# A change to a kernel

A Trainium2 kernel in Tile. Each change is traced through the code before it is run; then its result is given, and at the end why.

## The inputs

From the reference program:

~~~python
D_MODEL = 2048
BATCH = 1
SEQ = 256
DEPTH = 1
MIX_WIDTH = D_MODEL
ATTN_WIDTH = MIX_WIDTH // 2
CONV_WIDTH = MIX_WIDTH - ATTN_WIDTH
DIFF_HEAD_DIM = 64
DIFF_V_DIM = 2 * DIFF_HEAD_DIM
N_DIFF_HEADS = ATTN_WIDTH // DIFF_V_DIM
IN_COLS = 3 * ATTN_WIDTH + 2 * CONV_WIDTH
CONV_KERNEL = 31
D_FF = 5632
ROPE_THETA = 10000.0
Q_BLOCK = 128
RMS_EPS = 1e-6
LN_EPS = 1e-5
FFN_RESIDUAL_WEIGHT = 0.5
N_MOD = 9
POS_OFFSET_MAX = 1024
kernel_name = 'hybrid_diffattn_conformer_macaron_block'
_drawn_inputs = setup_inputs
def setup_inputs(seed: int = 0) -> dict:
    key = jax.random.key(seed)
    ks = jax.random.split(key, 32)
    f32 = jnp.float32
    D, F, L = D_MODEL, D_FF, DEPTH
    def nrm(k, shape, s):
        return jax.random.normal(k, shape, f32) * s
    gate_offset = jnp.repeat(jnp.tile(jnp.array([0.0, 0.0, 1.0], f32), 3), D)
    positions = (jnp.arange(SEQ, dtype=jnp.int32)[None, :]
                 + jax.random.randint(ks[2], (BATCH, 1), 0, POS_OFFSET_MAX, dtype=jnp.int32))
    return {
        'x': nrm(ks[0], (BATCH, SEQ, D), 1.0),
        'c': nrm(ks[1], (BATCH, D), 1.0),
        'positions': positions,
        'w_ada': nrm(ks[3], (L, D, N_MOD * D), 0.1 * D ** -0.5),
        'b_ada': nrm(ks[4], (L, N_MOD * D), 0.02) + gate_offset,
        'ffn1_norm': 1.0 + nrm(ks[5], (L, D), 0.02),
        'ffn1_w_gu': nrm(ks[6], (L, D, 2 * F), D ** -0.5),
        'ffn1_w_down': nrm(ks[7], (L, F, D), F ** -0.5),
        'mix_norm': 1.0 + nrm(ks[8], (L, D), 0.02),
        'w_in': nrm(ks[9], (L, D, IN_COLS), D ** -0.5),
        'q_norm': 1.0 + nrm(ks[10], (L, DIFF_HEAD_DIM), 0.02),
        'k_norm': 1.0 + nrm(ks[11], (L, DIFF_HEAD_DIM), 0.02),
        'lambda_q1': nrm(ks[12], (L, DIFF_HEAD_DIM), 0.1),
        'lambda_k1': nrm(ks[13], (L, DIFF_HEAD_DIM), 0.1),
        'lambda_q2': nrm(ks[14], (L, DIFF_HEAD_DIM), 0.1),
        'lambda_k2': nrm(ks[15], (L, DIFF_HEAD_DIM), 0.1),
        'subln': 1.0 + nrm(ks[16], (L, DIFF_V_DIM), 0.02),
        'conv_w': nrm(ks[17], (L, CONV_KERNEL, CONV_WIDTH), CONV_KERNEL ** -0.5),
        'conv_b': nrm(ks[18], (L, CONV_WIDTH), 0.02),
        'conv_ln_g': 1.0 + nrm(ks[19], (L, CONV_WIDTH), 0.02),
        'conv_ln_b': nrm(ks[20], (L, CONV_WIDTH), 0.02),
        'w_out': nrm(ks[21], (L, MIX_WIDTH, D), MIX_WIDTH ** -0.5),
        'ffn2_norm': 1.0 + nrm(ks[22], (L, D), 0.02),
        'ffn2_w_gu': nrm(ks[23], (L, D, 2 * F), D ** -0.5),
        'ffn2_w_down': nrm(ks[24], (L, F, D), F ** -0.5),
    }
def setup_inputs(seed=0):
    import zlib
    import numpy as np
    out = dict(_drawn_inputs(seed))
    spreads = {}
    factors = {'ffn1_norm': 5.569,
     'mix_norm': 3.45,
     'q_norm': 6.116,
     'k_norm': 6.576,
     'lambda_q2': 200.0,
     'subln': 155.055,
     'conv_b': 14.206,
     'conv_ln_g': 179.092,
     'conv_ln_b': 186.564,
     'ffn2_norm': 29.802,
     'lambda_q1': 3.284}
    for name, (base, spread) in spreads.items():
        noise = np.random.default_rng([zlib.crc32(name.encode()), seed]).standard_normal(out[name].shape)
        drawn = base * np.exp(spread * noise) if base else spread * noise
        out[name] = __import__('jax').numpy.asarray(drawn.astype(out[name].dtype))
    for name, factor in factors.items():
        out[name] = (out[name] * factor).astype(out[name].dtype)
    return out
~~~

## The kernel

This version passes the check below.

~~~python
from collections import deque
from contextlib import ExitStack, nullcontext
import numpy as np
import concourse.bass as bass
import concourse.tile as tile
from concourse import mybir
from concourse._compat import with_exitstack
F32 = mybir.dt.float32
F32R = mybir.dt.float32r
BF16 = mybir.dt.bfloat16
I32 = mybir.dt.int32
AF = mybir.ActivationFunctionType
ALU = mybir.AluOpType
AX = mybir.AxisListType
P = 128
D = 2048
S = 256
NT = 2
KT = 16
F = 5632
NCH = 22
NFT = 44
H = 8
DH = 64
CK = 31
UNITS = 3
ADA_OUT = 0.8
PRE = 3
DVE_COLS = 4
TAPS = 7
RMS_EPS = 1e-6
LN_EPS = 1e-5
LAM_INIT = 0.8 - 0.6 * float(np.exp(-0.3 * 0))
NEG = -1e30
_COLS = {}
def _cols():
    pos = 0
    for name, n in (("bada", 144), ("n1", 16), ("nm", 16), ("n2", 16), ("convw", 8 * CK), ("convb", 8),
                    ("lng", 8), ("lnb", 8), ("subln", 1), ("qn", DH), ("kn", DH), ("lam", 4 * DH),
                    ("inv", 32), ("ident", P), ("mask", P)):
        _COLS[name] = (pos, n)
        pos += n
    return pos
NCOLS = _cols()
@with_exitstack
def block_kernel(ctx: ExitStack, tc: tile.TileContext, x_in, c_in, pos_in, w_ada, small, w_gu1, w_dn1,
                 w_in, w_out, w_gu2, w_dn2, out):
    nc = tc.nc
    const = ctx.enter_context(tc.tile_pool(name="const", bufs=1))
    blkp = ctx.enter_context(tc.tile_pool(name="blkp", bufs=32))
    rawp = ctx.enter_context(tc.tile_pool(name="rawp", bufs=4))
    whp = ctx.enter_context(tc.tile_pool(name="whp", bufs=4))
    wlp = ctx.enter_context(tc.tile_pool(name="wlp", bufs=4))
    tmpp = ctx.enter_context(tc.tile_pool(name="tmpp", bufs=6))
    smp = ctx.enter_context(tc.tile_pool(name="smp", bufs=8))
    dramp = ctx.enter_context(tc.tile_pool(name="dramp", bufs=1, space=bass.MemoryType.DRAM))
    accp = ctx.enter_context(tc.tile_pool(name="accp", bufs=6, space=bass.MemoryType.PSUM))
    tpp = ctx.enter_context(tc.tile_pool(name="tpp", bufs=2, space=bass.MemoryType.PSUM))
    uid = [0]
    def nm(s):
        uid[0] += 1
        return f"{s}_{uid[0]}"
    def blk(shape, dtype=F32):
        return blkp.tile(shape, dtype, tag="blk", name=nm("blk"))
    def tmp(shape, dtype=F32):
        return tmpp.tile(shape, dtype, tag="tmp", name=nm("tmp"))
    def sm(shape, tag="sm"):
        return smp.tile(shape, F32, tag=tag, name=nm(tag))
    def acc_tile(shape=(P, 512)):
        return accp.tile(list(shape), F32, tag="acc", name=nm("acc"))
    def tp_tile(shape=(P, 512)):
        return tpp.tile(list(shape), F32, tag="tp", name=nm("tp"))
    c_bc = const.tile([P, D], F32, name="c_bc")
    c_row = [blk([1, 1024]) for _ in range(2)]
    ones_r = tmp([1, P])
    nc.gpsimd.memset(ones_r, 1.0)
    for i in range(2):
        nc.sync.dma_start(out=c_row[i], in_=c_in[:, i * 1024:(i + 1) * 1024])
        for j in range(2):
            pc = acc_tile()
            nc.tensor.matmul(pc, ones_r, c_row[i][:, j * 512:(j + 1) * 512], start=True, stop=True)
            o = (2 * i + j) * 512
            nc.scalar.activation(out=c_bc[:, o:o + 512], in_=pc, func=AF.Silu)
    cst = const.tile([P, NCOLS], F32, name="cst")
    pos_i = const.tile([P, NT], I32, name="pos_i")
    def col(name):
        p0, n = _COLS[name]
        return cst[:, p0:p0 + n]
    ident = col("ident")
    identb = const.tile([P, P], BF16, name="identb")
    maskb = const.tile([P, P], BF16, name="maskb")
    half = const.tile([P, 8], F32, name="half")
    nc.gpsimd.memset(half, -0.5)
    def rstd_of(ss, n, count, eps):
        nc.vector.tensor_scalar(out=ss, in0=ss, scalar1=1.0 / count, scalar2=eps, op0=ALU.mult, op1=ALU.add)
        nc.gpsimd.tensor_tensor(out=ss, in0=ss, in1=half[:, :n], op=ALU.pow)
    bg = deque()
    def fill(n):
        while n > 0 and bg:
            bg.popleft()()
            n -= 1
    def drain():
        while bg:
            bg.popleft()()
    ada_cols = {}
    def ada(j):
        g = j // 8
        if j % 8 == 0:
            ada_cols[g] = const.tile([P, 8], F32, name=f"ada{g}")
        raw = rawp.tile([P, D], F32, tag="raw", name=nm("raw"))
        nc.sync.dma_start(out=raw, in_=w_ada[j])
        nc.vector.tensor_tensor_reduce(out=raw, in0=raw, in1=c_bc, scale=1.0, scalar=0.0, op0=ALU.mult,
                                       op1=ALU.add, accum_out=ada_cols[g][:, j % 8:j % 8 + 1])
        if j % 2 == 1:
            p0, o = _COLS["bada"][0] + j - 1, j % 8 - 1
            nc.vector.tensor_add(out=ada_cols[g][:, o:o + 2], in0=ada_cols[g][:, o:o + 2], in1=cst[:, p0:p0 + 2])
    ada_next = [0]
    credit = [0.0]
    def ada_until(j):
        while ada_next[0] < j:
            ada(ada_next[0])
            ada_next[0] += 1
    def ada_share(r, limit):
        credit[0] += r
        while credit[0] >= 1.0:
            credit[0] -= 1.0
            if ada_next[0] < limit:
                ada(ada_next[0])
                ada_next[0] += 1
    mods = {}
    scales = const.tile([P, 3 * KT], F32, name="scales")
    def modulation(base, k, norm):
        if (base, k) not in mods:
            j = base + 2 * k
            a = ada_cols[j // 8]
            G = scales[:, base // 3 + k:base // 3 + k + 1]
            nc.vector.scalar_tensor_tensor(out=G, in0=a[:, j % 8:j % 8 + 1], scalar=1.0, in1=col(norm)[:, k:k + 1],
                                           op0=ALU.add, op1=ALU.mult)
            mods[base, k] = (G, a[:, j % 8 + 1:j % 8 + 2])
        return mods[base, k]
    def gate(base, scale):
        g = sm([P, KT], "gate")
        for i in range(2):
            nc.vector.tensor_scalar(out=g[:, 8 * i:8 * i + 8], in0=ada_cols[base // 8 + i], scalar1=scale,
                                    scalar2=None, op0=ALU.mult)
        tp = tp_tile()
        nc.tensor.transpose(tp[:KT, :P], g, ident)
        row = tmp([KT, P])
        nc.scalar.copy(out=row, in_=tp[:KT, :P])
        line = dramp.tile([KT, P], F32, name=nm("gate_line"))
        nc.sync.dma_start(out=line, in_=row)
        res = []
        for pr in range(2):
            b = blk([P, 2, 512])
            src = line[8 * pr:8 * pr + 8, :].rearrange("k p -> (k p)").partition_broadcast(P)
            nc.sync.dma_start(out=b.rearrange("p a b -> p (a b)"), in_=src)
            res += [b[:, 0, :], b[:, 1, :]]
        return res
    def w_tile(src, held=False):
        raw = rawp.tile([P, 4, 512], F32, tag="raw", name=nm("raw"))
        nc.sync.dma_start(out=raw, in_=src.rearrange("p (k n) -> p k n", k=4))
        parts = []
        for h in range(2):
            hi = blk([P, 2, 512], F32R) if held else whp.tile([P, 2, 512], F32R, tag="whi", name=nm("whi"))
            nc.scalar.copy(out=hi, in_=raw[:, 2 * h:2 * h + 2, :])
            lo = blk([P, 2, 512], F32R) if held else wlp.tile([P, 2, 512], F32R, tag="wlo", name=nm("wlo"))
            nc.vector.tensor_sub(out=lo, in0=raw[:, 2 * h:2 * h + 2, :], in1=hi.bitcast(F32))
            parts.append((hi, lo))
        return lambda j: (parts[j // 2][0][:, j % 2, :], parts[j // 2][1][:, j % 2, :])
    def mm3(acc, a, w, start, stop):
        ah, al = a
        wh, wl = w
        nc.tensor.matmul(acc, ah, wh, start=start, stop=False)
        nc.tensor.matmul(acc, ah, wl, start=False, stop=False)
        nc.tensor.matmul(acc, al, wh, start=False, stop=stop)
    def mm_tile(accs, w, act, k0, start, stop, ts=(0, 1)):
        for j in range(4):
            for t in ts:
                mm3(accs[t], act(k0 + j, t), w(j), start and j == 0, stop and j == 3)
    def split_from_psum(tp, hi, lo):
        nc.scalar.copy(out=hi, in_=tp)
        nc.vector.tensor_sub(out=lo, in0=tp, in1=hi.bitcast(F32))
    x = []
    def square_sum(n, t, dst, vec=False):
        q = tmp([P, 512])
        if vec:
            nc.vector.tensor_tensor_reduce(out=q, in0=x[n][:, t, :], in1=x[n][:, t, :], scale=1.0, scalar=0.0,
                                           op0=ALU.mult, op1=ALU.add, accum_out=dst[:, t, n:n + 1])
            return
        nc.scalar.activation(out=q, in_=x[n][:, t, :], func=AF.Square, accum_out=dst[:, t, n:n + 1])
    class Norm:
        def __init__(self, base, norm, ss_, dve_cols=2):
            self.base, self.norm, self.ss, self.dve_cols = base, norm, ss_, dve_cols
            self.r = [None] * NT
            self.hh, self.hl = [None] * 4, [None] * 4
            self.done = set()
        def rstd(self, t):
            r = sm([P, 1], "rstd")
            nc.vector.tensor_reduce(out=r, in_=self.ss[:, t, :], axis=AX.X, op=ALU.add)
            rstd_of(r, 1, D, RMS_EPS)
            self.r[t] = r
        def begin(self, kb, t, vec):
            if self.r[t] is None:
                self.rstd(t)
            if self.hh[kb] is None:
                self.hh[kb], self.hl[kb] = blk([P, 4, S], F32R), blk([P, 4, S], F32R)
            xn = tmp([P, 512])
            if vec:
                nc.vector.tensor_scalar(out=xn, in0=x[kb][:, t, :], scalar1=self.r[t], scalar2=None, op0=ALU.mult)
            else:
                nc.scalar.activation(out=xn, in_=x[kb][:, t, :], func=AF.Identity, scale=self.r[t])
            tp = tp_tile((P, 4, P))
            for j in range(4):
                nc.tensor.transpose(tp[:, j, :], xn[:, j * P:(j + 1) * P], ident)
            return tp, tmp([P, 4, P])
        def tile(self, st_, kb, t, j):
            tp, hf = st_
            G, SH = modulation(self.base, 4 * kb + j, self.norm)
            hi = self.hh[kb][:, j, t * P:(t + 1) * P]
            nc.vector.tensor_scalar(out=hf[:, j, :], in0=tp[:, j, :], scalar1=G, scalar2=SH, op0=ALU.mult,
                                    op1=ALU.add)
            nc.scalar.copy(out=hi, in_=hf[:, j, :])
            self.last = nc.vector.tensor_sub(out=self.hl[kb][:, j, t * P:(t + 1) * P], in0=hf[:, j, :],
                                             in1=hi.bitcast(F32))
        def piece(self, kb, t, fine=False):
            if (kb, t) in self.done:
                return
            self.done.add((kb, t))
            st_ = self.begin(kb, t, fine)
            if fine:
                for j in range(4):
                    self.tile(st_, kb, t, j)
                return
            tp, hf = st_
            hi = self.hh[kb][:, :, t * P:(t + 1) * P]
            lo = self.hl[kb][:, :, t * P:(t + 1) * P]
            for j in range(4):
                G, SH = modulation(self.base, 4 * kb + j, self.norm)
                if j < self.dve_cols:
                    nc.vector.tensor_scalar(out=hf[:, j, :], in0=tp[:, j, :], scalar1=G, scalar2=SH, op0=ALU.mult,
                                            op1=ALU.add)
                else:
                    nc.scalar.activation(out=hf[:, j, :], in_=tp[:, j, :], func=AF.Identity, scale=G, bias=SH)
            nc.scalar.copy(out=hi, in_=hf)
            nc.vector.tensor_sub(out=lo, in0=hf, in1=hi.bitcast(F32))
        def act(self, k, t):
            sl_ = (slice(None), k % 4, slice(t * P, (t + 1) * P))
            return self.hh[k // 4][sl_], self.hl[k // 4][sl_]
    HOLD = 3
    HOLD_DN = 2
    def ffn(st, w_gu, w_dn, gate_base, ada_a, ada_b, nxt, n_a2):
        base = st.base
        act = st.act
        parts = [None] * NCH
        last_part = [None]
        def stage_a(c, w, accs, ts):
            mm_tile(accs, w, act, 0, True, True, ts)
            if parts[c] is None:
                parts[c] = blk([P, NT, 512])
            for t in ts:
                last_part[0] = nc.scalar.copy(out=parts[c][:, t, :], in_=accs[t])
        def pieces(after=None):
            for kb in range(1, 4 if after else 3):
                if ada_next[0] >= base + 8 * kb + 8:
                    with tc.issue_after(after.ins) if after else nullcontext():
                        for t in range(NT):
                            st.piece(kb, t)
        if not st.done:
            sts = [st.begin(0, t, True) for t in range(NT)]
            accs, ws = [[acc_tile() for _ in range(NT)] for _ in range(3)], []
            for j in range(4):
                ada_until(base + 2 * j + 2)
                if j < 3:
                    ws.append(w_tile(w_gu[j, 0], True))
                for t in range(NT):
                    st.done.add((0, t))
                    st.tile(sts[t], 0, t, j)
            for j in range(4):
                for c in range(3):
                    for t in range(NT):
                        mm3(accs[c][t], act(j, t), ws[c](j), j == 0, j == 3)
            for c in range(3):
                parts[c] = blk([P, NT, 512])
                for t in range(NT):
                    nc.scalar.copy(out=parts[c][:, t, :], in_=accs[c][t])
        else:
            first = [(c, w_tile(w_gu[c, 0], c > 0), [acc_tile() for _ in range(NT)]) for c in range(3)]
            for t in range(NT):
                for c, w, accs in first:
                    stage_a(c, w, accs, (t,))
            with tc.issue_after(st.last.ins):
                ada_share(ada_a[0] * 3, ada_a[1])
        for c in range(3, NCH):
            w = w_tile(w_gu[c, 0])
            stage_a(c, w, [acc_tile() for _ in range(NT)], (0, 1))
            ada_share(ada_a[0], ada_a[1])
            pieces()
        start_of = [1] * NCH
        for c in range(3, 3 + n_a2):
            ada_until(base + 16)
            pieces(last_part[0])
            w = w_tile(w_gu[c, 1])
            accs = [acc_tile() for _ in range(NT)]
            mm_tile(accs, w, act, 4, True, True)
            for t in range(NT):
                nc.vector.tensor_add(out=parts[c][:, t, :], in0=accs[t], in1=parts[c][:, t, :])
            ada_share(ada_a[0], ada_a[1])
            start_of[c] = 2
        aT = [None] * NCH
        def finish(c, accs):
            p = parts[c]
            tp = tp_tile((P, 2, S))
            for t in range(NT):
                nc.vector.tensor_add(out=p[:, t, :], in0=accs[t], in1=p[:, t, :])
                nc.scalar.activation(out=p[:, t, :256], in_=p[:, t, :256], func=AF.Silu)
                nc.vector.tensor_mul(out=p[:, t, 256:], in0=p[:, t, :256], in1=p[:, t, 256:])
                for i in range(2):
                    nc.tensor.transpose(tp[:, i, t * P:(t + 1) * P], p[:, t, 256 + i * P:256 + (i + 1) * P], ident)
            a = blk([P, 2, 2, S], F32R)
            split_from_psum(tp, a[:, 0], a[:, 1])
            aT[c] = a
        groups = [[0, 1, 2]] + [[c] for c in range(3, NCH)]
        pend = []
        for g in groups:
            accs = {c: [acc_tile() for _ in range(NT)] for c in g}
            for pc in range(start_of[g[0]], 4):
                ada_until(base + 8 * pc + 8)
                pieces(last_part[0])
                for c in g:
                    w = w_tile(w_gu[c, pc])
                    mm_tile(accs[c], w, act, 4 * pc, pc == start_of[c], pc == 3)
                    if len(g) > 1:
                        ada_share(ada_a[0], ada_a[1])
                        pieces(last_part[0])
                    else:
                        ada_share(ada_b[0], ada_b[1])
                    if pc == start_of[c]:
                        while pend:
                            finish(*pend.pop(0))
            for c in g:
                pend.append((c, accs[c]))
        def a_act(k, t):
            a = aT[k // 2]
            return a[:, 0, k % 2, t * P:(t + 1) * P], a[:, 1, k % 2, t * P:(t + 1) * P]
        gbc = None
        def evac(n, accs, ts=(0, 1)):
            for t in ts:
                m = tmp([P, 512])
                nc.vector.tensor_mul(out=m, in0=accs[t], in1=gbc[n])
                nc.vector.tensor_add(out=x[n][:, t, :], in0=x[n][:, t, :], in1=m)
                if nxt is None:
                    nc.sync.dma_start(out=out[t * P:(t + 1) * P, n * 512:(n + 1) * 512], in_=x[n][:, t, :])
                else:
                    square_sum(n, t, nxt.ss)
        prev = None
        for n in range(4):
            accs = [acc_tile() for _ in range(NT)]
            held = []
            for pc in range(11):
                hold = n == 3 and pc >= 11 - HOLD_DN
                w = w_tile(w_dn[n, pc], hold and pc == 10)
                ada_share(ada_b[0], ada_b[1])
                if hold:
                    held.append((pc, w))
                    continue
                mm_tile(accs, w, a_act, 4 * pc, pc == 0, pc == 10)
                if pc == 0:
                    while pend:
                        finish(*pend.pop(0))
                    if prev is not None:
                        evac(*prev)
                        prev = None
                if n == 0 and pc == 6 and nxt is norm_m:
                    attention_constants()
                if n == 0 and pc == 2:
                    ada_until(gate_base + 16)
                    gbc = gate(gate_base, 0.5)
            if held:
                if nxt is not None:
                    ada_until(nxt.base + 32)
                for t in range(NT):
                    for pc, w in held:
                        mm_tile(accs, w, a_act, 4 * pc, pc == 0, pc == 10, (t,))
                    evac(n, accs, (t,))
                    if nxt is not None:
                        nxt.piece(0, t, True)
            prev = (n, accs)
    gcs = {}
    nlam = const.tile([P, 1], F32, name="nlam")
    sl = const.tile([P, 1], F32, name="sl")
    lsum = const.tile([P, 2], F32, name="lsum")
    def attention_constants():
        nc.vector.tensor_copy(out=identb, in_=ident)
        nc.vector.tensor_copy(out=maskb, in_=col("mask"))
        pos_f = const.tile([P, NT], F32, name="pos_f")
        nc.vector.tensor_copy(out=pos_f, in_=pos_i)
        ang = const.tile([P, NT, 32], F32, name="ang")
        for t in range(NT):
            nc.vector.tensor_scalar(out=ang[:, t, :], in0=col("inv"), scalar1=pos_f[:, t:t + 1], scalar2=None,
                                    op0=ALU.mult)
        trig = tmp([P, 2, NT, 32])
        two_pi = 2.0 * np.pi
        pieces, rest = [], two_pi
        for bits in (5, 13, 21):
            v = float(np.floor(rest * 2.0 ** bits) / 2.0 ** bits)
            pieces.append(v)
            rest -= v
        pieces.append(float(np.float32(rest)))
        magic = 1.5 * 2.0 ** 23
        for i, (quarter, shift) in enumerate(((0.25, np.pi / 2), (0.0, 0.0))):
            kq = tmp([P, NT, 32])
            nc.vector.tensor_scalar(out=kq, in0=ang, scalar1=1.0 / two_pi, scalar2=quarter, op0=ALU.mult, op1=ALU.add)
            nc.vector.tensor_scalar(out=kq, in0=kq, scalar1=magic, scalar2=None, op0=ALU.add)
            nc.vector.tensor_scalar(out=kq, in0=kq, scalar1=-magic, scalar2=None, op0=ALU.add)
            r = trig[:, i]
            src = ang
            for v in pieces:
                nc.vector.scalar_tensor_tensor(out=r, in0=kq, scalar=-v, in1=src, op0=ALU.mult, op1=ALU.add)
                src = r
            if shift:
                nc.vector.tensor_scalar(out=r, in0=r, scalar1=shift, scalar2=None, op0=ALU.add)
            nc.vector.tensor_scalar(out=r, in0=r, scalar1=3.1415925, scalar2=-3.1415925, op0=ALU.min, op1=ALU.max)
        nc.scalar.activation(out=trig, in_=trig, func=AF.Sin)
        for name, sc in (("qn", 0.125), ("kn", 1.0)):
            g = col(name)
            gc = const.tile([P, NT, DH], F32, name=f"gc_{name}")
            gs = const.tile([P, NT, DH], F32, name=f"gs_{name}")
            for t in range(NT):
                for h2 in range(2):
                    o = slice(32 * h2, 32 * h2 + 32)
                    r = slice(32 - 32 * h2, 64 - 32 * h2)
                    nc.vector.scalar_tensor_tensor(out=gc[:, t, o], in0=trig[:, 0, t, :], scalar=sc, in1=g[:, o],
                                                   op0=ALU.mult, op1=ALU.mult)
                    nc.vector.scalar_tensor_tensor(out=gs[:, t, o], in0=trig[:, 1, t, :], scalar=sc if h2 else -sc,
                                                   in1=g[:, r], op0=ALU.mult, op1=ALU.mult)
            gcs[name] = (gc, gs)
        lam_p = col("lam")
        for i in range(2):
            lt = tmp([P, DH])
            nc.vector.tensor_tensor_reduce(out=lt, in0=lam_p[:, 2 * i * DH:(2 * i + 1) * DH],
                                           in1=lam_p[:, (2 * i + 1) * DH:(2 * i + 2) * DH], scale=1.0, scalar=0.0,
                                           op0=ALU.mult, op1=ALU.add, accum_out=lsum[:, i:i + 1])
        nc.vector.tensor_scalar(out=sl, in0=col("subln"), scalar1=1.0 - LAM_INIT, scalar2=None, op0=ALU.mult)
    norm1 = Norm(0, "n1", sm([P, NT, 4], "ss"))
    norm_m = Norm(48, "nm", sm([P, NT, 4], "ss"), DVE_COLS)
    norm2 = Norm(96, "n2", sm([P, NT, 4], "ss"))
    for n in range(4):
        b = blk([P, NT, 512])
        nc.sync.dma_start(out=b, in_=x_in[:, n * 512:(n + 1) * 512].rearrange("(t p) n -> p t n", p=P))
        x.append(b)
        for t in range(NT):
            square_sum(n, t, norm1.ss, t == 1)
    nc.sync.dma_start(out=cst, in_=small)
    nc.sync.dma_start(out=pos_i, in_=pos_in)
    ffn(norm1, w_gu1, w_dn1, 32, (0.78, 32), (0.67, 96), norm_m, 5)
    st = norm_m
    act = st.act
    upad = [None] * 4
    ytile = [blk([P, 4, S]) for _ in range(2)]
    def conv_tap(cc, i, j):
        ct = 2 * cc + i
        y = ytile[ct // 4][:, ct % 4, :]
        p0 = _COLS["convw"][0] + ct * CK + j
        w = cst[:, p0:p0 + 1]
        u = upad[cc][:, i, j:j + S]
        if j == 0:
            b0 = _COLS["convb"][0] + ct
            nc.scalar.activation(out=y, in_=u, func=AF.Identity, scale=w, bias=cst[:, b0:b0 + 1])
        else:
            nc.vector.scalar_tensor_tensor(out=y, in0=u, scalar=w, in1=y, op0=ALU.mult, op1=ALU.add)
    def conv_chunk(cc, accs):
        tp = tp_tile((P, 2, S))
        for t in range(NT):
            sg = tmp([P, 256])
            nc.scalar.activation(out=sg, in_=accs[t][:, 256:], func=AF.Sigmoid)
            u = tmp([P, 256])
            nc.vector.tensor_mul(out=u, in0=accs[t][:, :256], in1=sg)
            for i in range(2):
                nc.tensor.transpose(tp[:, i, t * P:(t + 1) * P], u[:, i * P:(i + 1) * P], ident)
        ub = blk([P, 2, S + CK - 1])
        nc.gpsimd.memset(ub[:, :, :CK - 1], 0.0)
        nc.scalar.copy(out=ub[:, :, CK - 1:], in_=tp)
        upad[cc] = ub
        for j in range(CK):
            for i in range(2):
                bg.append(lambda i=i, j=j: conv_tap(cc, i, j))
    qT, kz, vv, rq_of = {}, {}, {}, {}
    def qk_chunk(name, g, accs):
        gc, gs = gcs["qn" if name == "q" else "kn"]
        if name == "q":
            dst = blk([P, 4, S])
            qT[g] = dst
        else:
            dst = [blk([P, 4, S]) for _ in range(2)]
            nc.gpsimd.memset(dst[0][DH:, :, :], 0.0)
            nc.gpsimd.memset(dst[1][:DH, :, :], 0.0)
            kz[g] = dst
        for t in range(NT):
            a3 = accs[t].rearrange("p (h d) -> p h d", d=DH)
            sq = tmp([P, 8, DH])
            rs = sm([P, 8], "rs8")
            for i in range(8):
                nc.scalar.activation(out=sq[:, i, :], in_=a3[:, i, :], func=AF.Square, accum_out=rs[:, i:i + 1])
            rstd_of(rs, 8, DH, RMS_EPS)
            if name == "q":
                rq_of[g, t] = rs
            A = tmp([P, 8, DH])
            nc.vector.tensor_mul(out=A, in0=a3, in1=gc[:, t, :].unsqueeze(1).to_broadcast([P, 8, DH]))
            B = tmp([P, 8, DH])
            for h2 in range(2):
                o = slice(32 * h2, 32 * h2 + 32)
                r = slice(32 - 32 * h2, 64 - 32 * h2)
                nc.vector.tensor_mul(out=B[:, :, o], in0=a3[:, :, r],
                                     in1=gs[:, t, o].unsqueeze(1).to_broadcast([P, 8, 32]))
            nc.vector.tensor_add(out=A, in0=A, in1=B)
            if name == "k":
                for i in range(8):
                    nc.scalar.activation(out=A[:, i, :], in_=A[:, i, :], func=AF.Identity, scale=rs[:, i:i + 1])
            tp = tp_tile((P, 4, P))
            Af = A.rearrange("p h d -> p (h d)")
            for i in range(4):
                nc.tensor.transpose(tp[:, i, :], Af[:, i * P:(i + 1) * P], ident)
            ts = slice(t * P, (t + 1) * P)
            if name == "q":
                nc.scalar.copy(out=dst[:, :, ts], in_=tp)
            else:
                nc.scalar.copy(out=dst[0][:DH, :, ts], in_=tp[:DH])
                nc.scalar.copy(out=dst[1][DH:, :, ts], in_=tp[DH:])
    def v_chunk(g, accs):
        v = blk([P, NT, 512])
        for t in range(NT):
            nc.scalar.copy(out=v[:, t, :], in_=accs[t])
        vv[g] = v
    mh, ml = [None] * 4, [None] * 4
    avs = {}
    aTs_of = {}
    def attn_probs(g, qb, hh_):
        nk = qb + 1
        sc = acc_tile((P, 2, S))
        for m in range(2):
            for kb in range(nk):
                o = sc[:, m, kb * P:(kb + 1) * P]
                nc.tensor.matmul(o, qT[g][:, hh_, qb * P:(qb + 1) * P], kz[g][m][:, hh_, kb * P:(kb + 1) * P],
                                 start=True, stop=kb != qb)
                if kb == qb:
                    nc.tensor.matmul(o, identb, maskb, start=False, stop=True)
        nmax = sm([P, 2], "nmax")
        nc.vector.tensor_reduce(out=nmax, in_=sc[:, :, :nk * P], axis=AX.X, op=ALU.max, negate=True)
        rq = rq_of[g, qb][:, 2 * hh_:2 * hh_ + 2]
        nc.vector.tensor_mul(out=nmax, in0=nmax, in1=rq)
        pr = tmp([P, 2, S])
        sums = sm([P, 2], "sums")
        for m in range(2):
            nc.scalar.activation(out=pr[:, m, :nk * P], in_=sc[:, m, :nk * P], func=AF.Exp, bias=nmax[:, m:m + 1],
                                 scale=rq[:, m:m + 1], accum_out=sums[:, m:m + 1])
        nc.vector.reciprocal(out=sums, in_=sums)
        nc.vector.tensor_mul(out=sums[:, 1:2], in0=sums[:, 1:2], in1=nlam)
        nc.scalar.activation(out=pr[:, 1, :nk * P], in_=pr[:, 1, :nk * P], func=AF.Identity, scale=sums[:, 1:2])
        nc.vector.scalar_tensor_tensor(out=pr[:, 0, :nk * P], in0=pr[:, 0, :nk * P], scalar=sums[:, 0:1],
                                       in1=pr[:, 1, :nk * P], op0=ALU.mult, op1=ALU.add)
        tp = tp_tile((P, 2, P))
        for kb in range(nk):
            nc.tensor.transpose(tp[:, kb, :], pr[:, 0, kb * P:(kb + 1) * P], ident)
        if hh_ == 0:
            aTs_of[g, qb] = blk([P, 4, 2, P])
        nc.scalar.copy(out=aTs_of[g, qb][:, hh_, :nk, :], in_=tp[:, :nk, :])
    def attn_av(g, qb, hh_):
        nk = qb + 1
        aTs = aTs_of[g, qb][:, hh_]
        if hh_ == 0:
            avs[(g, qb)] = acc_tile((P, 4, P))
        av = avs[(g, qb)]
        for kb in range(nk):
            nc.tensor.matmul(av[:, hh_, :], aTs[:, kb, :], vv[g][:, kb, hh_ * P:(hh_ + 1) * P],
                             start=kb == 0, stop=kb == nk - 1)
        if hh_ == 3:
            sq = tmp([P, 4, P])
            rs = sm([P, 4], "rs4")
            for i in range(4):
                nc.scalar.activation(out=sq[:, i, :], in_=av[:, i, :], func=AF.Square, accum_out=rs[:, i:i + 1])
            rstd_of(rs, 4, 2 * DH, RMS_EPS)
            on = tmp([P, 4, P])
            for i in range(4):
                nc.scalar.activation(out=on[:, i, :], in_=av[:, i, :], func=AF.Identity, scale=rs[:, i:i + 1])
            tp2 = tp_tile((P, 4, P))
            for i in range(4):
                nc.tensor.transpose(tp2[:, i, :], on[:, i, :], ident)
            if mh[g] is None:
                mh[g], ml[g] = blk([P, 4, S], F32R), blk([P, 4, S], F32R)
            ts = slice(qb * P, (qb + 1) * P)
            hi = mh[g][:, :, ts]
            nc.scalar.activation(out=hi, in_=tp2, func=AF.Identity, scale=sl)
            nc.vector.scalar_tensor_tensor(out=ml[g][:, :, ts], in0=tp2, scalar=sl, in1=hi.bitcast(F32),
                                           op0=ALU.mult, op1=ALU.subtract)
    def conv_ln():
        ones = tmp([P, 1])
        nc.gpsimd.memset(ones, 1.0 / 1024.0)
        def channel_mean(src):
            m = tp_tile((P, NT))
            for t in range(NT):
                for ct in range(8):
                    nc.tensor.matmul(m[:, t:t + 1], src[ct // 4][:, ct % 4, t * P:(t + 1) * P], ones,
                                     start=ct == 0, stop=ct == 7)
            return m
        def spread(v):
            r = tp_tile((P, S))
            for t in range(NT):
                nc.tensor.transpose(r[:, t * P:(t + 1) * P], v[:, t:t + 1].to_broadcast([P, P]), ident)
            return r
        mv = sm([P, NT], "rv")
        nc.vector.tensor_copy(out=mv, in_=channel_mean(ytile))
        mean = spread(mv)
        sqs = []
        for b in range(2):
            nc.vector.tensor_sub(out=ytile[b], in0=ytile[b], in1=mean.unsqueeze(1).to_broadcast([P, 4, S]))
            q = blk([P, 4, S])
            nc.scalar.activation(out=q, in_=ytile[b], func=AF.Square)
            sqs.append(q)
        rv = sm([P, NT], "rv")
        nc.vector.tensor_scalar(out=rv, in0=channel_mean(sqs), scalar1=LN_EPS, scalar2=None, op0=ALU.add)
        nc.gpsimd.tensor_tensor(out=rv, in0=rv, in1=half[:, :NT], op=ALU.pow)
        rs = spread(rv)
        for b in range(2):
            nc.vector.tensor_mul(out=ytile[b], in0=ytile[b], in1=rs.unsqueeze(1).to_broadcast([P, 4, S]))
            g0, b0 = _COLS["lng"][0] + 4 * b, _COLS["lnb"][0] + 4 * b
            for i in range(4):
                nc.scalar.activation(out=ytile[b][:, i, :], in_=ytile[b][:, i, :], func=AF.Silu,
                                     scale=cst[:, g0 + i:g0 + i + 1], bias=cst[:, b0 + i:b0 + i + 1])
            mh[2 + b], ml[2 + b] = blk([P, 4, S], F32R), blk([P, 4, S], F32R)
            nc.scalar.copy(out=mh[2 + b], in_=ytile[b])
            nc.vector.tensor_sub(out=ml[2 + b], in0=ytile[b], in1=mh[2 + b].bitcast(F32))
    kinds = [("q", 0), ("k", 0), ("q", 1), ("k", 1), ("v", 0), ("v", 1)]
    probs, avq = deque(), deque()
    def finish_mix(ci, accs):
        if ci < 4:
            conv_chunk(ci, accs)
            return
        kind, g = kinds[ci - 4]
        if kind == "v":
            v_chunk(g, accs)
            avq.extend((g, qb, h_) for qb in range(2) for h_ in range(4))
        else:
            qk_chunk(kind, g, accs)
            if kind == "k":
                if g == 0:
                    nc.scalar.activation(out=lsum, in_=lsum, func=AF.Exp)
                    nc.vector.tensor_sub(out=nlam, in0=lsum[:, 1:2], in1=lsum[:, 0:1])
                    nc.vector.tensor_scalar(out=nlam, in0=nlam, scalar1=-LAM_INIT, scalar2=None, op0=ALU.add)
                probs.extend((g, qb, h_) for qb in range(2) for h_ in range(4))
    pend = []
    first = [(c, w_tile(w_in[c, 0], c > 0), [acc_tile() for _ in range(NT)]) for c in range(HOLD)]
    for t in range(NT):
        for c, w, accs in first:
            mm_tile(accs, w, act, 0, True, False, (t,))
    for ci in range(10):
        p0 = 1 if ci < HOLD else 0
        accs = first[ci][2] if ci < HOLD else [acc_tile() for _ in range(NT)]
        for pc in range(p0, 4):
            for t in range(NT):
                st.piece(pc, t)
            w = w_tile(w_in[ci, pc], ci == 0 and pc <= PRE)
            mm_tile(accs, w, act, 4 * pc, pc == 0, pc == 3)
            if pc == p0:
                while pend:
                    finish_mix(*pend.pop(0))
            fill(TAPS)
            for _ in range(UNITS):
                if probs:
                    attn_probs(*probs.popleft())
                if avq:
                    attn_av(*avq.popleft())
        pend.append((ci, accs))
    while pend:
        finish_mix(*pend.pop(0))
    while probs:
        attn_probs(*probs.popleft())
    drain()
    while avq:
        attn_av(*avq.popleft())
    conv_ln()
    gbc = gate(80, 1.0)
    def m_act(k, t):
        return mh[k // 4][:, k % 4, t * P:(t + 1) * P], ml[k // 4][:, k % 4, t * P:(t + 1) * P]
    def evac_out(n, accs, ts=(0, 1)):
        for t in ts:
            m = tmp([P, 512])
            nc.vector.tensor_mul(out=m, in0=accs[t], in1=gbc[n])
            nc.vector.tensor_add(out=x[n][:, t, :], in0=x[n][:, t, :], in1=m)
            square_sum(n, t, norm2.ss)
    accs = {}
    def out_tile(n, pc, start, stop, held=False):
        w = w_tile(w_out[n, pc], held)
        if start:
            accs[n] = [acc_tile() for _ in range(NT)]
        if held:
            return w
        mm_tile(accs[n], w, m_act, 4 * pc, start, stop)
        ada_share(ADA_OUT, 112)
    for pc in range(4):
        for n in range(3):
            out_tile(n, pc, pc == 0, pc == 3)
    held = []
    out_tile(3, 0, True, False)
    for pc in range(1, 4):
        held.append((pc, out_tile(3, pc, False, False, True)))
    for n in range(3):
        evac_out(n, accs[n])
    ada_until(104)
    for t in range(NT):
        for pc, w in held:
            mm_tile(accs[3], w, m_act, 4 * pc, False, pc == 3, (t,))
        evac_out(3, accs[3], (t,))
        norm2.piece(0, t, True)
    ffn(norm2, w_gu2, w_dn2, 128, (0.78, 128), (0.5, 144), None, 3)
def _f(a):
    return np.ascontiguousarray(a)
def _layout(inputs):
    g = {k: np.asarray(v) for k, v in inputs.items()}
    def cols(v, n):
        return v.reshape(n, P).T
    order = []
    for sh, sc, gt in ((0, 1, 2), (3, 4, 5), (6, 7, 8)):
        for k in range(KT):
            order += [(sc, k), (sh, k)]
        order += [(gt, k) for k in range(KT)]
    rows = [m * KT + k for m, k in order]
    w_ada = g["w_ada"][0].T.reshape(144, P, D)[rows]
    b_ada = g["b_ada"][0].reshape(144, P)[rows].T
    def rep(v):
        return np.broadcast_to(v.reshape(1, -1), (P, v.size))
    inv = (10000.0 ** (-np.arange(0, DH, 2, dtype=np.float64) / DH)).astype(np.float32)
    mask = np.where(np.arange(P)[None, :] <= np.arange(P)[:, None], 0.0, NEG).astype(np.float32)
    conv_w = g["conv_w"][0].T.reshape(8, P, CK).transpose(1, 0, 2).reshape(P, 8 * CK)
    parts = {
        "bada": b_ada, "n1": cols(g["ffn1_norm"][0], 16), "nm": cols(g["mix_norm"][0], 16),
        "n2": cols(g["ffn2_norm"][0], 16), "convw": conv_w, "convb": cols(g["conv_b"][0], 8),
        "lng": cols(g["conv_ln_g"][0], 8), "lnb": cols(g["conv_ln_b"][0], 8), "subln": cols(g["subln"][0], 1),
        "qn": rep(g["q_norm"][0]), "kn": rep(g["k_norm"][0]),
        "lam": rep(np.concatenate([g["lambda_q1"][0], g["lambda_k1"][0], g["lambda_q2"][0], g["lambda_k2"][0]])),
        "inv": rep(inv), "ident": np.eye(P, dtype=np.float32), "mask": mask,
    }
    small = np.concatenate([parts[n] for n in _COLS], axis=1)
    def tiles(w, cols_list):
        k = w.shape[0]
        w4 = w.reshape(k // 512, 4, P, -1)
        res = np.empty((len(cols_list), k // 512, P, 4, 512), w.dtype)
        for i, cl in enumerate(cols_list):
            o = 0
            for a, b in cl:
                res[i, :, :, :, o:o + b - a] = w4[..., a:b].transpose(0, 2, 1, 3)
                o += b - a
        return res.reshape(len(cols_list), k // 512, P, 2048)
    gu = [[(256 * c, 256 * c + 256), (F + 256 * c, F + 256 * c + 256)] for c in range(NCH)]
    dn = [[(512 * n, 512 * n + 512)] for n in range(4)]
    wi = [[(3072 + 256 * c, 3328 + 256 * c), (4096 + 256 * c, 4352 + 256 * c)] for c in range(4)]
    for m, hg in ((0, 0), (1, 0), (0, 1), (1, 1), (2, 0), (2, 1)):
        wi.append([(1024 * m + 512 * hg, 1024 * m + 512 * hg + 512)])
    return {
        "x": _f(g["x"][0]), "c": _f(g["c"]), "positions": _f(g["positions"][0].reshape(NT, P).T),
        "w_ada": _f(w_ada), "small": _f(small),
        "w_gu1": tiles(g["ffn1_w_gu"][0], gu), "w_dn1": tiles(g["ffn1_w_down"][0], dn),
        "w_in": tiles(g["w_in"][0], wi), "w_out": tiles(g["w_out"][0], dn),
        "w_gu2": tiles(g["ffn2_w_gu"][0], gu), "w_dn2": tiles(g["ffn2_w_down"][0], dn),
    }
def kernel(**inputs):
    import concourse.bacc as bacc
    from concourse.bass_utils import run_bass_kernel_spmd
    nc = bacc.Bacc("TRN2", target_bir_lowering=False, num_devices=1, dynamic_dma_scratch_size=1024)
    arrays, args = {}, []
    for name, a in _layout(inputs).items():
        arrays[f"in_{name}_dram"] = a
        args.append(nc.dram_tensor(f"in_{name}_dram", a.shape, mybir.dt.from_np(a.dtype), kind="ExternalInput").ap())
    o = nc.dram_tensor("out_0_dram", (S, D), F32, kind="ExternalOutput").ap()
    with tile.TileContext(nc) as tc:
        block_kernel(tc, *args, o)
    r = run_bass_kernel_spmd(nc, [arrays], core_ids=[0])
    return r.results[0]["out_0_dram"].reshape(1, S, D)
~~~

## The check

Each version is built for the chip and then run in the instruction-level simulator with its race detector on. The run must end, and the outputs must be finite and agree with the reference within bounds. A version can fail by a data race, a semaphore race, a deadlock, NaN or inf, wrong values, a read of memory that it has not written, or a refusal by the build. The simulator fills memory that was never written with NaN and refuses most reads of bytes that still belong to an earlier tile. Tile gives a tile its slot at its first write; tiles of one tag take their slots in the order in which the code first writes them, while other ready work may be reordered; a deadlock over slots is found when the kernel is built.

## Change 1, to the kernel above

~~~diff
--- before.py
+++ after.py
@@ -27,6 +27,8 @@
 ADA_OUT = 0.8
 PRE = 3
 DVE_COLS = 4
+AHEAD = 3
+EXT = (1,) * 3 + (2,) * 3 + (3,) * 5
 TAPS = 7
 RMS_EPS = 1e-6
 LN_EPS = 1e-5
@@ -35,9 +37,9 @@
 _COLS = {}
 def _cols():
     pos = 0
-    for name, n in (("bada", 144), ("n1", 16), ("nm", 16), ("n2", 16), ("convw", 8 * CK), ("convb", 8),
-                    ("lng", 8), ("lnb", 8), ("subln", 1), ("qn", DH), ("kn", DH), ("lam", 4 * DH),
-                    ("inv", 32), ("ident", P), ("mask", P)):
+    for name, n in (("bada", 144), ("ident", P), ("n1", 16), ("nm", 16), ("n2", 16), ("convw", 8 * CK),
+                    ("convb", 8), ("lng", 8), ("lnb", 8), ("subln", 1), ("qn", DH), ("kn", DH), ("lam", 4 * DH),
+                    ("inv", 32), ("mask", P)):
         _COLS[name] = (pos, n)
         pos += n
     return pos
@@ -132,6 +134,7 @@
     def modulation(base, k, norm):
         if (base, k) not in mods:
             j = base + 2 * k
+            ada_until(j + 2)
             a = ada_cols[j // 8]
             G = scales[:, base // 3 + k:base // 3 + k + 1]
             nc.vector.scalar_tensor_tensor(out=G, in0=a[:, j % 8:j % 8 + 1], scalar=1.0, in1=col(norm)[:, k:k + 1],
@@ -139,6 +142,7 @@
             mods[base, k] = (G, a[:, j % 8 + 1:j % 8 + 2])
         return mods[base, k]
     def gate(base, scale):
+        ada_until(base + 16)
         g = sm([P, KT], "gate")
         for i in range(2):
             nc.vector.tensor_scalar(out=g[:, 8 * i:8 * i + 8], in0=ada_cols[base // 8 + i], scalar1=scale,
@@ -156,27 +160,31 @@
             nc.sync.dma_start(out=b.rearrange("p a b -> p (a b)"), in_=src)
             res += [b[:, 0, :], b[:, 1, :]]
         return res
-    def w_tile(src, held=False):
+    w_dma = [None]
+    def w_tile(src, held=False, ks=(0, 4)):
+        k0, n = ks[0], ks[1] - ks[0]
         raw = rawp.tile([P, 4, 512], F32, tag="raw", name=nm("raw"))
-        nc.sync.dma_start(out=raw, in_=src.rearrange("p (k n) -> p k n", k=4))
-        parts = []
-        for h in range(2):
+        w_dma[0] = nc.sync.dma_start(out=raw[:, :n, :], in_=src.rearrange("p (k n) -> p k n", k=4)[:, k0:k0 + n, :])
+        views = {}
+        for h in range(0, n, 2):
+            m = min(2, n - h)
             hi = blk([P, 2, 512], F32R) if held else whp.tile([P, 2, 512], F32R, tag="whi", name=nm("whi"))
-            nc.scalar.copy(out=hi, in_=raw[:, 2 * h:2 * h + 2, :])
+            nc.scalar.copy(out=hi[:, :m, :], in_=raw[:, h:h + m, :])
             lo = blk([P, 2, 512], F32R) if held else wlp.tile([P, 2, 512], F32R, tag="wlo", name=nm("wlo"))
-            nc.vector.tensor_sub(out=lo, in0=raw[:, 2 * h:2 * h + 2, :], in1=hi.bitcast(F32))
-            parts.append((hi, lo))
-        return lambda j: (parts[j // 2][0][:, j % 2, :], parts[j // 2][1][:, j % 2, :])
+            nc.vector.tensor_sub(out=lo[:, :m, :], in0=raw[:, h:h + m, :], in1=hi[:, :m, :].bitcast(F32))
+            for j in range(m):
+                views[k0 + h + j] = (hi[:, j, :], lo[:, j, :])
+        return lambda j: views[j]
     def mm3(acc, a, w, start, stop):
         ah, al = a
         wh, wl = w
         nc.tensor.matmul(acc, ah, wh, start=start, stop=False)
         nc.tensor.matmul(acc, ah, wl, start=False, stop=False)
         nc.tensor.matmul(acc, al, wh, start=False, stop=stop)
-    def mm_tile(accs, w, act, k0, start, stop, ts=(0, 1)):
-        for j in range(4):
+    def mm_tile(accs, w, act, k0, start, stop, ts=(0, 1), ks=(0, 4)):
+        for j in range(*ks):
             for t in ts:
-                mm3(accs[t], act(k0 + j, t), w(j), start and j == 0, stop and j == 3)
+                mm3(accs[t], act(k0 + j, t), w(j), start and j == ks[0], stop and j == ks[1] - 1)
     def split_from_psum(tp, hi, lo):
         nc.scalar.copy(out=hi, in_=tp)
         nc.vector.tensor_sub(out=lo, in0=tp, in1=hi.bitcast(F32))
@@ -248,41 +256,45 @@
             return self.hh[k // 4][sl_], self.hl[k // 4][sl_]
     HOLD = 3
     HOLD_DN = 2
-    def ffn(st, w_gu, w_dn, gate_base, ada_a, ada_b, nxt, n_a2):
+    def ffn(st, w_gu, w_dn, gate_base, ada_a, ada_b, nxt, n_a2, n_a3):
         base = st.base
         act = st.act
         parts = [None] * NCH
         last_part = [None]
-        def stage_a(c, w, accs, ts):
-            mm_tile(accs, w, act, 0, True, True, ts)
+        def stage_a(c, w, accs, ts, n=4):
+            mm_tile(accs, w, act, 0, True, True, ts, (0, n))
             if parts[c] is None:
                 parts[c] = blk([P, NT, 512])
             for t in ts:
                 last_part[0] = nc.scalar.copy(out=parts[c][:, t, :], in_=accs[t])
         def pieces(after=None):
-            for kb in range(1, 4 if after else 3):
+            for kb in range(1, 4 if after and not any(e < 4 for e in ext) else 3):
                 if ada_next[0] >= base + 8 * kb + 8:
                     with tc.issue_after(after.ins) if after else nullcontext():
                         for t in range(NT):
                             st.piece(kb, t)
+        begun = 4 * bool(st.done)
+        ext = [4] * NCH
         if not st.done:
             sts = [st.begin(0, t, True) for t in range(NT)]
-            accs, ws = [[acc_tile() for _ in range(NT)] for _ in range(3)], []
-            for j in range(4):
-                ada_until(base + 2 * j + 2)
-                if j < 3:
-                    ws.append(w_tile(w_gu[j, 0], True))
-                for t in range(NT):
-                    st.done.add((0, t))
-                    st.tile(sts[t], 0, t, j)
-            for j in range(4):
-                for c in range(3):
-                    for t in range(NT):
-                        mm3(accs[c][t], act(j, t), ws[c](j), j == 0, j == 3)
-            for c in range(3):
-                parts[c] = blk([P, NT, 512])
-                for t in range(NT):
-                    nc.scalar.copy(out=parts[c][:, t, :], in_=accs[c][t])
+            ws = []
+            for c in range(NCH + AHEAD):
+                if c < NCH:
+                    ext[c] = EXT[c] if c < len(EXT) else 4
+                    while begun < ext[c]:
+                        with tc.issue_after(w_dma[0].ins) if c else nullcontext():
+                            ada_until(base + 2 * begun + 2)
+                        for t in range(NT):
+                            st.done.add((0, t))
+                            st.tile(sts[t], 0, t, begun)
+                        begun += 1
+                    ws.append(w_tile(w_gu[c, 0], False, (0, ext[c])))
+                    with tc.issue_after(w_dma[0].ins):
+                        ada_share(ada_a[0] * ext[c] / 4, ada_a[1])
+                if c >= AHEAD:
+                    cc = c - AHEAD
+                    stage_a(cc, ws[cc], [acc_tile() for _ in range(NT)], (0, 1), ext[cc])
+                    pieces()
         else:
             first = [(c, w_tile(w_gu[c, 0], c > 0), [acc_tile() for _ in range(NT)]) for c in range(3)]
             for t in range(NT):
@@ -290,22 +302,33 @@
                     stage_a(c, w, accs, (t,))
             with tc.issue_after(st.last.ins):
                 ada_share(ada_a[0] * 3, ada_a[1])
-        for c in range(3, NCH):
-            w = w_tile(w_gu[c, 0])
-            stage_a(c, w, [acc_tile() for _ in range(NT)], (0, 1))
-            ada_share(ada_a[0], ada_a[1])
-            pieces()
-        start_of = [1] * NCH
+            for c in range(3, NCH):
+                w = w_tile(w_gu[c, 0])
+                stage_a(c, w, [acc_tile() for _ in range(NT)], (0, 1))
+                ada_share(ada_a[0], ada_a[1])
+                pieces()
+        def segments(c, first, last):
+            left = [(0, (ext[c], 4))] if first == 0 and ext[c] < 4 else []
+            return left + [(pc, (0, 4)) for pc in range(max(first, 1), last)]
+        start_of = [0] * NCH
         for c in range(3, 3 + n_a2):
-            ada_until(base + 16)
+            upto = 2 if c < 3 + n_a2 - n_a3 else 3
+            ada_until(base + 8 * upto)
+            if nxt is norm_m and c == 3:
+                with tc.issue_after(w_dma[0].ins):
+                    nc.sync.dma_start(out=cst[:, first_cols:], in_=small[:, first_cols:])
+                    nc.sync.dma_start(out=pos_i, in_=pos_in)
             pieces(last_part[0])
-            w = w_tile(w_gu[c, 1])
             accs = [acc_tile() for _ in range(NT)]
-            mm_tile(accs, w, act, 4, True, True)
+            seg = segments(c, 0, upto)
+            for i, (pc, ks) in enumerate(seg):
+                w = w_tile(w_gu[c, pc], False, ks)
+                mm_tile(accs, w, act, 4 * pc, i == 0, i == len(seg) - 1, (0, 1), ks)
+            ext[c] = 4
             for t in range(NT):
                 nc.vector.tensor_add(out=parts[c][:, t, :], in0=accs[t], in1=parts[c][:, t, :])
             ada_share(ada_a[0], ada_a[1])
-            start_of[c] = 2
+            start_of[c] = upto
         aT = [None] * NCH
         def finish(c, accs):
             p = parts[c]
@@ -323,18 +346,19 @@
         pend = []
         for g in groups:
             accs = {c: [acc_tile() for _ in range(NT)] for c in g}
-            for pc in range(start_of[g[0]], 4):
+            for i, (pc, ks) in enumerate(segments(g[0], start_of[g[0]], 4)):
                 ada_until(base + 8 * pc + 8)
                 pieces(last_part[0])
                 for c in g:
-                    w = w_tile(w_gu[c, pc])
-                    mm_tile(accs[c], w, act, 4 * pc, pc == start_of[c], pc == 3)
+                    w = w_tile(w_gu[c, pc], False, ks)
+                    mm_tile(accs[c], w, act, 4 * pc, i == 0, pc == 3, (0, 1), ks)
+                    ext[c] = 4
                     if len(g) > 1:
                         ada_share(ada_a[0], ada_a[1])
                         pieces(last_part[0])
                     else:
                         ada_share(ada_b[0], ada_b[1])
-                    if pc == start_of[c]:
+                    if i == 0:
                         while pend:
                             finish(*pend.pop(0))
             for c in g:
@@ -373,7 +397,6 @@
                 if n == 0 and pc == 6 and nxt is norm_m:
                     attention_constants()
                 if n == 0 and pc == 2:
-                    ada_until(gate_base + 16)
                     gbc = gate(gate_base, 0.5)
             if held:
                 if nxt is not None:
@@ -450,9 +473,9 @@
         x.append(b)
         for t in range(NT):
             square_sum(n, t, norm1.ss, t == 1)
-    nc.sync.dma_start(out=cst, in_=small)
-    nc.sync.dma_start(out=pos_i, in_=pos_in)
-    ffn(norm1, w_gu1, w_dn1, 32, (0.78, 32), (0.67, 96), norm_m, 5)
+    first_cols = _COLS["nm"][0]
+    nc.sync.dma_start(out=cst[:, :first_cols], in_=small[:, :first_cols])
+    ffn(norm1, w_gu1, w_dn1, 32, (0.78, 32), (0.67, 96), norm_m, 8, 2)
     st = norm_m
     act = st.act
     upad = [None] * 4
@@ -711,7 +734,7 @@
             mm_tile(accs[3], w, m_act, 4 * pc, False, pc == 3, (t,))
         evac_out(3, accs[3], (t,))
         norm2.piece(0, t, True)
-    ffn(norm2, w_gu2, w_dn2, 128, (0.78, 128), (0.5, 144), None, 3)
+    ffn(norm2, w_gu2, w_dn2, 128, (0.78, 128), (0.5, 144), None, 3, 0)
 def _f(a):
     return np.ascontiguousarray(a)
 def _layout(inputs):
~~~

### Trace

1. The hunks in order.
- `AHEAD = 3`, `EXT = (1,1,1,2,2,2,3,3,3,3,3)`: new constants.
- `_cols`: `ident` moves to second place. Offsets become bada 0–143, ident 144–271, n1 272–287, nm from 288.
- `modulation` and `gate` call `ada_until` themselves.
- `w_tile(…, ks)`: partial load `raw[:, :n, :]`, one "whi" and one "wlo" tile per pair of k rows, and `w_dma[0]` recorded.
- `mm_tile(…, ks)`: start at `ks[0]`, stop at `ks[1] - 1`.
- `ffn` first stage: a look-ahead loop with `w_tile(w_gu[c, 0], False, (0, ext[c]))`. The tags are "whi" and "wlo" (4 slots each), and `stage_a` runs `AHEAD` chunks behind.
- `pieces`: kb 3 is gated on `ext`.
- `segments`, `n_a3`, the second `cst` DMA and the `pos_i` DMA moved into the `c == 3` trip.
- The groups loop runs over `segments`.
- Calls: `cst[:, :288]` loaded first; `ffn(…, 8, 2)` and `ffn(…, 3, 0)`.

2. Layout. `small = np.concatenate([parts[n] for n in _COLS], axis=1)` follows the insertion order of `_COLS`, so host and kernel agree on the new offsets.

3. Split load of `cst`: is any column from 288 on read before the second DMA? Before the `c == 3` trip of the second loop, the first `ffn` reads `bada` in `ada` (columns up to 143), `ident` in `begin`, and `col("n1")` in `modulation`. All lie below `first_cols = 288`. `attention_constants` (mask, inv, qn, kn, lam, subln, `pos_i`) is called at `n == 0 and pc == 6` of the down loop. `nxt.piece(0, t, True)` reads "nm" at `n == 3`. Both are traced after `nc.sync.dma_start(out=cst[:, first_cols:], …)`, which gives them their writer.

4. `w_tile` with odd n. For n = 1: h = 0, m = 1, views {k0}. For n = 3: h = 0, m = 2, then h = 2, m = 1. The copy and the subtraction read `raw[:, h:h + m, :]`, inside the loaded `raw[:, :n, :]`, and the views cover only `hi[:, j, :]` with j < m. No unwritten byte is read. Tiles per call and per tag: n = 1 → 1, n = 2 → 1, n = 3 → 2, n = 4 → 2.

5. Does `act(j, t)` exist when `stage_a` needs it? `begun` rises to `ext[c]` before `ws[c]` is made: k = 0 at c = 0, k = 1 at c = 3, k = 2 at c = 6, k = 3 at c = 11. `stage_a(cc)` uses k < `ext[cc]`, and these were written at trip cc or earlier by `st.tile(sts[t], 0, t, begun)`.

6. The "whi" slots in the look-ahead loop (`whp` has `bufs=4`). At trip c the code writes `ws[c]` and then traces `stage_a(c - 3)`. Tile numbers by chunk: c0→0, c1→1, c2→2, c3→3, c4→4, c5→5, c6→6,7, c7→8,9, c8→10,11, c9→12,13, c10→14,15, c11→16,17, c12→18,19.
- Trip 3: tiles 0–3 are traced, then `stage_a(0)` reads tile 0. Four are live.
- Trip 6: tile 7 is traced while 3, 4, 5, 6 hold the slots, and the reader of 3, `stage_a(3)`, is traced after it.
- Trip 9: tiles 12, 13 are traced before `stage_a(6)`, eight tiles ahead in trace order.

Is this a cycle? Tile 7 needs tile 3 released, that is `stage_a(3)`'s matmuls. They need `hh[0]` k 0–1, tile 3 and two "acc" slots. None of these depends on tile 7, and ready work may be reordered, so the ScalarE evacuation `nc.scalar.copy(out=parts[c]…)` can go ahead of the blocked `hi` copy. The over-subscription alone only stalls; a cycle needs `stage_a` to depend on something behind a blocked tile.

7. Is `st.tile(…, begun)` behind a blocked tile? At c = 6, k = 2 needs `ada` rows 4, 5 (`ada_until(base + 2 * begun + 2)` = 6). `ada_share` credit: 0.195 × 3 = 0.585 after c = 2; rows 2, 3 come at c = 3; credit is 0.975 after c = 3, then 1.365 at c = 4 (row 4), 0.755 after c = 5. Row 5 comes at c = 6, issued after the DMA of `ws[5]`. In the "raw" order (4 slots) rows 4, 5 precede `ws[6]`, so they need only raws of `ws[≤5]` freed, which needs whi tiles ≤ 5, which needs `stage_a(≤1)`. For k = 3 at c = 11, `ada_until(8)`: credit 1.34 at c = 6 (row 6), 0.925, then 1.51 at c = 8 (row 7). Row 7 follows `ws[8]` in raw order, and its first reader `stage_a(11)` comes later than all of those. This chain has no loop.

8. The other tiles held by `sts`. `begin` returns `tp, tmp([P, 4, P])`. Both "tp" slots (`tpp`, `bufs=2`) are held by `sts[0]`, `sts[1]` until `st.tile(…, 3)` at c = 11. `pieces()` takes a `tp_tile` only once `ada_next >= 16`. Rows: c = 9 → 0.095 (row 8 at 1.095), c = 10 → 0.68, c = 11 → 1.46 (row 9), then about 0.78 a trip, so the count reaches 16 near c = 19–20. The old "tp" tiles are free by then. On "tmp" only two `hf` tiles are held out of 6.

9. "blk" slots (32). Live through the first stage: x 4, `hh[0]`/`hl[0]` 2, parts 22, which makes 28. kb 1 adds 2 → 30, and kb 2 adds 2 → 32. kb 3 needs two more, and a slot comes back only at `finish`, which also takes `a = blk(…)` while `parts[c]` is live. In `finish` the last readers of `p` are the transposes into `tp`, and `a` is first written afterwards by `split_from_psum`, so `a` can reuse the slot: net zero. Is 34 then needed? The groups loop needs `hh[3]` while all 22 parts are live: 4 + 8 + 22 = 34 > 32.

10. That count disagrees with `bufs=32` of the passing code, which has the same 4 + 8 + 22. Rechecking: `NCH = 22` parts, each `blk([P, NT, 512])`; `x` has 4; `hh`, `hl` have 4 each. The sum is 34 tiles only if `hh[0]`, `hl[0]` are still live. In the passing code their last readers are the first-stage matmuls, so they are released before kb 3: 4 + 6 + 22 = 32. This corrects step 9: the question is whether `hh[0]` is released before `hh[3]` is first written.

11. After the change `hh[0]` is read later, by the `left` segments `(0, (ext[c], 4))` of chunks 0–10. Chunks 3–10 take theirs in the second loop (`n_a2 = 8`, `ext[c] = 4` after each); c = 9, 10 have `upto = 3` and need kb 2, provided by `ada_until(24)` and `pieces`. Chunks 0–2 keep ext 1, so `any(e < 4 for e in ext)` holds kb 3 back. In group [0, 1, 2], `segments(0, 0, 4)` is evaluated once: (0, (1, 4)), then pc 1, 2, 3. All three chunks have ext 1, so the shared `ks` is right. `ext[2] = 4` is set after the last matmuls on `hh[0]` are traced, and only then can `pieces` open kb 3. Those matmuls need nothing from kb 3, so the two slots come free: 32 at peak.

12. Coverage and flags. Chunks 11–21 have `start_of` 0 and ext 4, so segments are pc 1–3; chunks 3–8 start at 2, and 9–10 at 3, where `i == 0` and `pc == 3` fall together. Each group opens with `start` on a fresh "acc" tile. In the second `ffn`, `st.done` is non-empty, ext is all 4, and `upto = 2` gives [(1, (0, 4))], the old single tile.

13. `issue_after` edges tie `ada` DMAs and the second `cst` load behind earlier-traced weight DMAs on the sync queue, in the same direction as the "raw" order.

14. No fault was followed to a failure. The riskiest places are the "whi"/"wlo" over-subscription of step 6, closed because `stage_a(cc)` depends on no later weight tile, and the 32-slot peak, closed by `not any(e < 4 for e in ext)`. A slot deadlock at build is the remaining risk. The version is expected to pass.

Verdict before the run: it passes the check (chance of passing: 70 in 100).

### Result

The version passed the check.

## Why change 1 passed

A near version read memory that it had not written, or went out of bounds:

~~~text
RuntimeError: Attempt to read data for sbuf tensor ada11_5496 (id: 882) accessed memory that's partially uninitialized
~~~

From that version to this one:

~~~diff
--- before.py
+++ after.py
@@ -135,4 +135,5 @@
         if (base, k) not in mods:
             j = base + 2 * k
+            ada_until(j + 2)
             a = ada_cols[j // 8]
             G = scales[:, base // 3 + k:base // 3 + k + 1]
@@ -142,4 +143,5 @@
         return mods[base, k]
     def gate(base, scale):
+        ada_until(base + 16)
         g = sm([P, KT], "gate")
         for i in range(2):
@@ -396,5 +398,4 @@
                     attention_constants()
                 if n == 0 and pc == 2:
-                    ada_until(gate_base + 16)
                     gbc = gate(gate_base, 0.5)
             if held:
~~~

`ada_cols[g]` is written one column per `ada(j)`, so a reader traced before that call reads unwritten bytes. `ada11` holds rows 88–95, the upper half of `gate(80, 1.0)` in the mixer. The mixer issues no `ada` before that gate, so those rows had come only from the first `ffn`'s `ada_share` credit under limit 96.

In both versions `ada_until(32)` forces rows 0–31 before the single-chunk groups, and the 0.78 shares stop at limit 32. The earlier kernel then had enough credit: 0.67 × (52 + 44) ≈ 64 more rows reach the cap of 96. After the change, single-chunk groups have 6×2 + 2×1 + 11×3 = 47 segments instead of 52. The leftover credit of 0.86 plus 0.67 × (47 + 44) gives 61 rows, so the count stops at 93 and rows 93–95 are not written before `gate(80, 1.0)`. The message names the tile, not the reader, but apart from the bias add inside `ada` the only reader of `ada11` is `gate`'s `ada_cols[base // 8 + i]` with i = 1, so the near version failed there.

`ada_until(base + 16)` inside `gate` forces rows up to 95 before that read. `ada_until(j + 2)` in `modulation` gives the same guarantee to scale and shift columns; whether it was needed alone is not run. The rule comes from the code and the message: each column must be written by a call traced before its reader, and fractional credit alone does not guarantee that. The pass also shows no slot deadlock in "whi", "wlo" or "blk".

On a chip. No chip run of this version is shown, and a pass in the simulator leaves that open.

The trace in hindsight. The trace reached the pass without testing the place that broke nearby: step 1 lists the new `ada_until` calls, but no step counts rows before `gate(80, 1.0)`. Steps 6 and 11 decided it, on slots. Step 6 assumed ready work passes a blocked tile; the result settles that and the 32-slot peak.

Step 7's row numbers hold: after `ada_until(4)` the c = 4 share issues row 4, and rows 5–7 follow as it says. Its one slip is to call `stage_a(11)` the first reader of row 7: `st.tile` reads it earlier in the c = 11 trip, still after row 7 is issued. Step 9 is right that `a` can reuse the slot of `p`, but its claim that a slot comes back only at `finish`, and so its 34, is false: `hh[0]` and `hl[0]` are released first, and step 10 corrected the 34 to 32. Step 8's `begin` count omits nothing that matters.

To carry over. When a change alters how many trips feed a credit-paced producer such as `ada_share`, recount how far it has advanced at every consumer, including those outside the edited function, or confirm that each consumer forces its rows with `ada_until` before reading.
